# A change to a kernel

A Trainium2 kernel in raw Bass. Each change is traced through the code before it is run; then its result is given, and at the end why.

## The inputs

From the reference program:

~~~python
D_MODEL = 1024
BATCH = 1
SEQ = 512
DEPTH = 1
EPS = 1e-6
D_FF = 4 * D_MODEL
M_HEADS = 4
M_DV = D_MODEL // 8
M_DQK = M_DV // 2
M_CONV = 5
M_CHUNK = 128
A_HEADS = 4
A_NOPE = D_MODEL // 8
A_ROPE = D_MODEL // 16
A_DV = D_MODEL // 8
A_DH = A_NOPE + A_ROPE
Q_LORA = D_MODEL // 4
KV_LORA = D_MODEL // 8
ROPE_THETA = 10000.0
Q_BLOCK = 128
M_QK_W = M_HEADS * M_DQK
M_V_W = M_HEADS * M_DV
N_GATES = 4 * M_HEADS
D_MIX = M_HEADS * M_DV + A_HEADS * A_DV
IN_WIDTHS = (M_QK_W, M_QK_W, M_V_W, M_V_W, N_GATES, Q_LORA, KV_LORA, A_ROPE)
D_IN = M_QK_W * 2 + M_V_W * 2 + N_GATES + Q_LORA + KV_LORA + A_ROPE
MIX_WIDTH = D_MODEL
RET_HEADS = 4
RET_DK = MIX_WIDTH // (2 * RET_HEADS)
RET_DV = MIX_WIDTH // (2 * RET_HEADS)
RET_WIDTH = RET_HEADS * RET_DV
RET_CHUNK = 128
DIFF_HEADS = 4
DIFF_DQK = MIX_WIDTH // (4 * DIFF_HEADS)
DIFF_DV = 2 * DIFF_DQK
DIFF_WIDTH = DIFF_HEADS * DIFF_DV
IN_COLS = sum(IN_SPLITS)
IN_OFFSETS = [int(o) for o in np.cumsum(IN_SPLITS)[:-1]]
def setup_inputs(seed=0):
    out = dict(first_inputs(seed))
    for name, value in second_inputs(seed + 1).items():
        if name != "x":
            out[name + "_2"] = value
    return out
def setup_inputs(seed=0):
    import zlib
    import numpy as np
    out = dict(_drawn_inputs(seed))
    spreads = {}
    factors = {'g_mix_norm': 3.108,
     'conv_b': 23.535,
     'g_mlstm_out': 4.918,
     'g_cq': 8.0,
     'g_ckv': 8.0,
     'g_q': 8.0,
     'g_k': 8.0,
     'norm_mix_g_2': 3.096,
     'diff_subln_g_2': 34.26,
     'norm_ffn_g_2': 22.719,
     'final_norm_g_2': 7.124,
     'g_ffn_norm': 3.625}
    for name, (base, spread) in spreads.items():
        noise = np.random.default_rng([zlib.crc32(name.encode()), seed]).standard_normal(out[name].shape)
        drawn = base * np.exp(spread * noise) if base else spread * noise
        out[name] = __import__('jax').numpy.asarray(drawn.astype(out[name].dtype))
    for name, factor in factors.items():
        out[name] = (out[name] * factor).astype(out[name].dtype)
    return out
~~~

## The kernel

This version passes the check below. Parts that the changes do not touch are left out, as marked.

~~~python
from contextlib import ExitStack
import numpy as np
import concourse.bass as bass
from concourse import mybir
F32 = mybir.dt.float32
BF16 = mybir.dt.bfloat16
U32 = mybir.dt.uint32
I32 = mybir.dt.int32
ALU = mybir.AluOpType
ACT = mybir.ActivationFunctionType
AX = mybir.AxisListType
P = 128
T = 512
NT = T // P
D = 1024
KD = D // P
EPS = 1e-6
H = 4
DQK = 64
# ... lines 20 to 22 left out
A_NOPE, A_ROPE = 128, 64
# ... lines 24 to 32 left out
P_HEADS = 8
TOPK = 16
N_KEYS = 128
LAMBDA_INIT = 0.2
CW = 512
FF_GROUPS = D_FF // CW
EX_GROUPS = N_KEYS // 4
RING = 4
CONSTS = {}
def constant_table():
# ... lines 43 to 59 left out
    at, cols = 0, []
# ... lines 61 to 65 left out
    return np.concatenate(cols, axis=1)
TABLE = constant_table()
# ... lines 68 to 74 left out
class Steps:
    def __init__(self, eng, sem):
        self.eng, self.sem, self.n = eng, sem, 0
    def did(self, instruction):
        instruction.then_inc(self.sem, 1)
        self.n += 1
    def wait(self):
        self.eng.wait_ge(self.sem, self.n)
def build(nc, ins, out):
    ctx = ExitStack()
    with ctx:
        def sbuf(name, shape, dt=F32):
            return ctx.enter_context(nc.sbuf_tensor(name, shape, dt))
        def sem(name):
            return ctx.enter_context(nc.semaphore(name))
        x_sb = sbuf("x_sb", [P, NT, D])
        consts = sbuf("consts", [P, TABLE.shape[1]])
        ring = sbuf("ring", [P, RING, 4096])
# ... lines 93 to 100 stand in the diff
            at, n = CONSTS[name]
            a = consts[:, at:at + n]
# ... lines 103 to 108 left out
        def part(base, at, *shape, dt=F32):
            n = 1
            for s in shape:
                n *= s
            words = n if dt is not BF16 else n // 2
            a = base[:, at:at + words]
            if dt is not F32:
                a = a.bitcast(dt)
            if len(shape) > 1:
                names = "abcd"[:len(shape)]
                a = a.rearrange("p (%s) -> p %s" % (" ".join(names), " ".join(names)),
                                **dict(zip(names, shape)))
            return a
# ... lines 122 to 236 left out
        HT = 16
# ... lines 238 to 242 left out
        TB = 32
        gate_block = [part(split_words, 0, P, TB), part(split_words, 4096, P, TB)]
        SELECTED, GATED, EARLY, PRE = 25, 16, 11, 12
        pre_rows = part(arena, 18432, 2, D)
        u_words = u_split[:, :, :].rearrange("p h n -> p (h n)")
        pre_split = u_words[:, 0:4 * D].rearrange("p (b h n) -> p b h n", b=2, h=2)
        pre_turned = u_words[:, 4 * D:8 * D].rearrange("p (b h k e) -> p b h k e", b=2, h=2, k=KD)
        gelu_pre = part(consts, 2 * P, 3, T)
# ... lines 251 to 260 stand in the diff
        turned_dram = nc.dram_tensor("turned_table", (PRE, P, 8 * D), BF16, kind="Internal").ap()
        gate_dram = nc.dram_tensor("gate_matrix", (P, T // TB, N_KEYS, TB), F32, kind="Internal").ap()
        x_in = [sem(f"x_in{t}") for t in range(NT)]
        const_in, small_in, mix_in = sem("const_in"), sem("small_in"), sem("mix_in")
        ring_in = [sem(f"ring_in{i}") for i in range(RING)]
# ... lines 266 to 270 left out
        w_hi, w_lo, w_used = sem("w_hi"), sem("w_lo"), sem("w_used")
# ... lines 272 to 286 left out
        ff_a, ff_relu, ff_hi, ff_lo, ff_b, ff_add = (sem(f"ff_{n}") for n in ("a", "relu", "hi", "lo", "b", "add"))
# ... lines 288 to 296 left out
            sem("gate_in"), sem("gate_exp"), sem("picks_ready"), sem("picks_turned"), sem("picks_out"))
        hot_keys, hot_hi_done, hot_lo_done, gate_mm, gate_out = (
# ... lines 299 to 306 stand in the diff
        u_across = [sem("u_across0"), sem("u_across1")]
        gelu_stored = [sem(f"gelu_stored{j}") for j in range(3)]
# ... lines 309 to 312 left out
        S_OUT, S_FF, S_IN2, S_OUT2, S_WQ, S_EX = 0, 2, 18, 25, 27, 31
# ... lines 314 to 328 left out
        def arrived(j4, rounds):
            return 16 * rounds + 16 + (16 if j4 == 0 else 0)
        def ring_chunk(j, cols=CW):
            return ring[:, j % RING, 0:KD * cols].rearrange("p (k n) -> p k n", k=KD)
        def chunk_here(eng, j):
            eng.wait_ge(ring_in[j % RING], 16 if j < RING else arrived(j % RING, j // RING))
        def high(s2, k):
            return split[:, s2, 0, :].rearrange("p (k n) -> p k n", k=k)
        def low(s2, k):
            return split[:, s2, 1, :].rearrange("p (k n) -> p k n", k=k)
        def pre_place(g):
            return g % RING, 9 + g // RING
        def u_place(g):
            return 2 + g % 2, (g + 12) // 2
        def v_place(s):
            return s % 2, 12 + s // 2
        def down_group(s):
            return s if s >= 2 * EARLY else (s // 2, EARLY + s // 2)[s % 2]
        def turned_pre(g):
            return ring[:, g % RING, :].bitcast(BF16).rearrange("p (j h k e) -> p h j k e", j=4, h=2, k=KD)
        def up_bank(m):
# ... lines 350 to 358 stand in the diff
        def turn_bank(stage, k):
            return (0, 1, 2, 3, 0, 1, 6, 7)[k] if stage == "mix2" else (0, 1, 4, 5)[k % 4]
        def gate_banks(k):
            return ps[:, 2 * (k % 2):2 * (k % 2) + 2, :].rearrange("p b (t n) -> p (b t) n", t=4)
        SMALLS = 26
        block = ctx.enter_context(nc.Block())
        @block.sync
        def _(sp):
            for t in range(NT):
                sp.dma_start(x_sb[:, t, :], ins["x"][0, t * P:(t + 1) * P, :]).then_inc(x_in[t], 16)
            sp.wait_ge(filled, 4)
            sp.dma_start(gains[:, G_MIX:G_MIX + KD], ins["g_mix_norm"][0].rearrange("(p k) -> p k", k=KD)).then_inc(mix_in, 16)
            sp.dma_start(consts[:, :], ins["table"]).then_inc(const_in, 16)
            w_in = ins["w_in"][0].rearrange("(p k) n -> p k n", k=KD)
            for p, c in enumerate(Z_ORDER):
                n = z_width(c)
                sp.dma_start(ring_chunk(p, n), w_in[:, :, c * CW:c * CW + n]).then_inc(ring_in[p], 16)
# ... lines 376 to 471 left out
            def load_u(g):
                load_rows(peer_u, g, u_place(g)[0])
            def load_v(s):
                load_rows(peer_v, down_group(s), v_place(s)[0])
# ... lines 476 to 479 left out
            def load_gates(s):
                sp.dma_start(gates[:, s % 2, :, :, :], gate_dram[:, :, bass.ds(down_group(s) * 4, 4), :]).then_inc(gates_in[s % 2], 16)
            def load_gelu(g):
                for j in range(3):
                    sp.wait_ge(gelu_stored[j], 16 * ((4 * (g + 1) - j + 2) // 3))
                sp.dma_start(gelu_back, gelu_dram[:, g, :, :]).then_inc(gelu_in, 16)
# ... lines 486 to 489 left out
            def turn_rows(half):
                for h in range(2):
                    sp.dma_start_transpose(turned_u[:, h, 2 * half:2 * half + 2, :, :].rearrange("p j k e -> p (j k) e"),
                                           u_split[:, h, half * 2 * D:(half + 1) * 2 * D]).then_inc(u_across[half], 16)
# ... lines 494 to 504 left out
            for g in range(RING, 10):
                sp.wait_ge(ex_a, 4 * (g - RING) + 4)
                load_turned(g)
            for n in range(16):
                store_gates(n)
                if n in (3, 7):
                    g = 10 + n // 4
                    sp.wait_ge(ex_a, 4 * (g - RING) + 4)
                    load_turned(g)
                if n == 11:
                    sp.wait_ge(ex_a, 4 * 9)
# ... lines 516 to 521 left out
            sp.wait_ge(ex_a, 4 * 10)
            load_v(1)
            sp.wait_ge(ex_a, 4 * 11)
            load_u(12)
# ... lines 526 to 566 stand in the diff
                sp.wait_ge(out_ready, t + 1)
                sp.dma_start(out[0, t * P:(t + 1) * P, :], out_rows[:, t, :]).then_inc(out_stored, 16)
            sp.wait_ge(out_stored, 16 * NT)
        @block.gpsimd
        def _(pool):
# ... lines 572 to 609 left out
            for q in range(4):
                cols = slice(q * 1024, (q + 1) * 1024)
# ... lines 612 to 641 left out
            def split_low_quarters(s):
                pool.wait_ge(w_hi, s + 1)
                for q in range(4):
                    cols = slice(q * 1024, (q + 1) * 1024)
                    low_done = pool.tensor_tensor(split[:, s % 2, 1, cols], ring[:, (s + 5) % RING, cols], split[:, s % 2, 0, cols], ALU.subtract)
# ... lines 647 to 684 left out
            def sums(t):
                if t >= 2:
                    pool.wait_ge(picks_top, 2 * t - 2)
                four = [P, P_HEADS, TOPK, TOPK]
                pool.tensor_tensor(cand[:, t % 2, :, :, :], top_v[:, t, 0::2, :].unsqueeze(3).to_broadcast(four),
                                   top_v[:, t, 1::2, :].unsqueeze(2).to_broadcast(four), ALU.add).then_inc(cands, 1)
# ... lines 691 to 717 stand in the diff
        def _(act):
            own = Steps(act, own_a)
            squares = Steps(act, ssq_done)
            def sum_squares(src, spare, column):
# ... lines 722 to 728 left out
            for k in range(KD):
                act.wait_ge(turned, k + 1)
                act.activation(hT[:, k, :], bank(k % 2), ACT.Copy, scale=gains[:, G_MIX + k:G_MIX + k + 1]).then_inc(turned_hi, 1)
# ... lines 732 to 772 left out
            for i, b in enumerate((0, 1, 4)):
                act.wait_ge(turned, TURN["latent"] + i + 1)
                dst, gain = (cqT[:, i, :], G_CQ + i) if i < 2 else (ckvT, G_CKV)
# ... lines 776 to 944 left out
            def early_gelu(m):
# ... lines 946 to 950 left out
                act.dma_start(gelu_dram[:, m // 4, m % 4, :], gelu_pre[:, m % 3, :]).then_inc(gelu_stored[m % 3], 16)
            def gate_step(n):
# ... lines 953 to 956 left out
                act.activation(gate_block[n // 4 % 2][:, :, at:at + HB].rearrange("p n t -> p t n"),
                               gate_banks(n), ACT.Copy).then_inc(gate_out, 1)
# ... lines 959 to 969 left out
            def u_high(g, slot, rounds):
                act.wait_ge(ring_in[slot], arrived(slot, rounds))
                if not isinstance(g, int) or g > EARLY + 1:
# ... lines 973 to 1039 stand in the diff
            def turn(n, dst_bank, src):
                for t in range(NT):
                    mm = pe.transpose(bank(dst_bank)[:, t * P:(t + 1) * P], src(t), ident)
# ... lines 1043 to 1245 left out
            def three_pass(dst, hi, lo, w_hi_, w_lo_, steps, turning=None, low_pass=None):
                terms = [(a, b, k) for a, b in ((hi, w_hi_), (hi, w_lo_), (lo, w_hi_)) for k in range(steps)]
                for n, (a, b, k) in enumerate(terms):
                    if turning is not None and n < steps:
                        pe.wait_ge(turned_hi, TURN[turning] + k + 1)
                    if turning is not None and n // steps == low_pass:
                        pe.wait_ge(turned_lo, TURN_LO[turning] + k + 1)
                    mm = pe.matmul(dst, a(k), b(k), start=n == 0, stop=n == len(terms) - 1)
                return mm
# ... lines 1255 to 1382 left out
            def ret_value(h):
# ... lines 1384 to 1388 left out
                for c in range(NC):
                    dst = bank(5)[:, c * P:(c + 1) * P]
# ... lines 1391 to 1436 left out
            def half_query(n):
# ... lines 1438 to 1441 left out
                wh, wl = high(s % 2, KD), low(s % 2, KD)
# ... lines 1443 to 1468 left out
            def up_begins(g, j):
                if isinstance(g, int) and g < PRE:
                    if j == 0:
                        slot, rounds = pre_place(g)
# ... lines 1473 to 1480 stand in the diff
                for n, (a, b) in enumerate(terms):
                    mm = pe.matmul(up_bank(j), a, b, start=n == 0, stop=n == len(terms) - 1)
                mm.then_inc(ex_a, 1)
            def expert_up(g):
                for j in range(4):
                    up_tile(g, j)
            def gate_step(n):
# ... lines 1488 to 1490 left out
                for t in range(HB):
                    h, a, b = HB * n // HT % HOTS, (HB * n % HT + t) // 2, t % 2
                    dst = gate_banks(n)[:, t, :]
# ... lines 1494 to 1507 left out
            for m in range(SELECTED, SELECTED + GATED):
                up_begins(m // 4, m % 4)
                terms = up_terms(m // 4, m % 4)
                for q in range(4):
                    gate_step(4 * (m - SELECTED) + q)
                    for n in range(6 * q, 6 * q + 6):
                        mm = pe.matmul(up_bank(m), *terms[n], start=n == 0, stop=n == len(terms) - 1)
# ... lines 1515 to 1545 stand in the diff
            dve.wait_ge(rstd_done, 1)
            for t in range(NT):
                dve.tensor_scalar(xn1[:, t, :], x_sb[:, t, :], rstd[:, t:t + 1], None, ALU.mult).then_inc(xn_done, 1)
# ... lines 1549 to 1620 left out
            def running_max():
                own.wait()
                for i in range(NC):
# ... lines 1624 to 1630 left out
                    if i < NC - 1:
                        for d in range(2):
                            c = i if d == 0 else NC - 1 - i
                            last = c * P + (P - 1 if d == 0 else 0)
# ... lines 1635 to 2026 left out
            four = [P, P_HEADS, TOPK, TOPK]
# ... lines 2028 to 2056 left out
            dve.tensor_tensor(gateT[:, 1, :], bank(2), gateT[:, 0, :], ALU.subtract).then_inc(picks_out, 1)
            dve.wait_ge(picks_out, 3)
            four = [P, HT // 2, P, 2]
            numbers = iota2.unsqueeze(1).to_broadcast(four)
            for k in range(T // HT):
# ... lines 2062 to 2065 left out
                    dve.tensor_tensor(hot_2[:, h, :, :, :], numbers, by_token(keyT[:, 1, :]), ALU.is_equal).then_inc(hot_keys, 1)
                    dve.tensor_tensor(hot_1[:, h, :, :, :], numbers, by_token(keyT[:, 0, :]), ALU.is_equal).then_inc(hot_keys, 1)
                    dve.wait_ge(hot_keys, 2 * k + 1)
# ... lines 2069 to 2117 stand in the diff
                dve.scalar_tensor_tensor(out_rows[:, t, :], x_sb[:, t, :], rstd[:, t:t + 1], out_gain, ALU.mult, ALU.mult).then_inc(out_ready, 1)
            for t in range(NT):
                add_one(31, 2 * t)
                add_one(31, 2 * t + 1)
# ... lines 2122 to 2140 left out
~~~

## The check

Each version is built for the chip and then run in the instruction-level simulator with its race detector on. The run must end, and the outputs must be finite and agree with the reference within bounds. A version can fail by a data race, a semaphore race, a deadlock, NaN or inf, wrong values, a read of memory that it has not written, or a refusal by the build. The simulator fills memory that was never written with NaN and refuses most reads of bytes that still belong to an earlier tile. The race detector takes semaphore waits and drains, with what follows from them, as order. Queue order serves between TensorE's matmuls and transposes, except in the row-tile case below; on another engine it does not order a compute instruction's write after an earlier compute instruction's read, whatever the distance. It also counts as data races, when nothing orders them, two engines on one PSUM bank and 32-partition quadrant, reads included; two matmuls from different row tiles of one tiling mode into one bank and quadrant; and two Pool instructions in which different Q7 cores both read or both write the same 16 partitions, the cores being counted from each operand's start partition. A wait on an engine's compute instruction covers its earlier compute instructions. Most reads of SBUF or PSUM bytes last written under another tensor's name are refused, padding included.

## Change 1, to the kernel above

~~~diff
--- before.py
+++ after.py
@@ -93,8 +93,8 @@
         split = sbuf("split", [P, 2, 2, 4096], BF16)
         arena = sbuf("arena", [P, 20480])
         gains = sbuf("gains", [P, 64])
-        small = sbuf("small", [P, 640])
-        bcast = sbuf("bcast", [P, 656])
+        small = sbuf("small", [P, 624])
+        bcast = sbuf("bcast", [P, 1024])
         u_split = sbuf("u_split", [P, 2, 4096], BF16)
         ps = ctx.enter_context(nc.psum_tensor("ps", [P, 8, 512], F32))
         def const(name, **dims):
@@ -251,10 +251,17 @@
         gelu_back = part(arena, 8192, 4, T)
         gates = part(arena, 16384, 2, T // TB, 4, TB)
         turned_u = part(arena, 0, 2, 4, KD, P, dt=BF16)
-        gelu = part(arena, 10240, 2, T)
-        act_g = part(arena, 11264, 2, T)
-        ex_hi = part(arena, 12288, 2, 4, T, dt=BF16)
-        ex_lo = part(arena, 14336, 2, 4, T, dt=BF16)
+        whole_hi = part(arena, 10240, 4, T, dt=BF16)
+        whole_lo = part(arena, 11264, 4, T, dt=BF16)
+        part_hi = [part(arena, at, 7, 2, T // 2, dt=BF16) for at in (8192, 12288)]
+        part_lo = [part(arena, at + 1792, 7, 2, T // 2, dt=BF16) for at in (8192, 12288)]
+        last_hi = part(arena, 12288, 4, T, dt=BF16)
+        last_lo = part(arena, 13312, 4, T, dt=BF16)
+        sums_1 = [consts[:, 0:512], consts[:, 512:1024]]
+        sums_5 = [consts[:, 1024:1536], consts[:, 1536:2048]]
+        sums_6 = [bcast[:, 0:512], bcast[:, 512:1024]]
+        sums_7 = [small[:, 112:624], arena[:, 15872:16384]]
+        split_flat = split[:, :, :, :].rearrange("p s h n -> p (s h n)")
         out_gain = part(arena, 0, D)
         out_rows = part(arena, 4096, NT, D)
         gelu_dram = nc.dram_tensor("early_activations", (P, EARLY, 4, T), F32, kind="Internal").ap()
@@ -299,8 +306,10 @@
             sem("hot_keys"), sem("hot_hi_done"), sem("hot_lo_done"), sem("gate_mm"), sem("gate_out"))
         gate_stored = [sem("gate_stored0"), sem("gate_stored1")]
         gates_in = [sem("gates_in0"), sem("gates_in1")]
-        ex_a, ex_gelu, ex_mul, ex_hi_done, ex_lo_done, ex_b, ex_add = (
-            sem(n) for n in ("ex_a", "ex_gelu", "ex_mul", "ex_hi_done", "ex_lo_done", "ex_b", "ex_add"))
+        ex_a, ex_gelu, ex_mul, ex_b, ex_add = (sem(n) for n in ("ex_a", "ex_gelu", "ex_mul", "ex_b", "ex_add"))
+        whole_hi_done, whole_lo_done = sem("whole_hi_done"), sem("whole_lo_done")
+        part_hi_done, part_step, part_lo_done = sem("part_hi_done"), sem("part_step"), sem("part_lo_done")
+        v_hi, v_sums, v_lo = sem("v_hi"), sem("v_sums"), sem("v_lo")
         pre_hi, pre_lo = sem("pre_hi"), sem("pre_lo")
         pre_in, pre_across, pre_stored = ([sem(f"pre_{n}{b}") for b in range(2)] for n in ("in", "across", "stored"))
         u_split_hi, u_split_lo = sem("u_split_hi"), sem("u_split_lo")
@@ -350,9 +359,23 @@
             return bank((6, 7, 4, 5)[m % 4])
         def down_bank(b):
             return bank(b % 4)
-        def group_summed(eng, g):
-            if not isinstance(g, int) or g >= 2:
-                eng.wait_ge(ex_b, 8 * g - 7)
+        def outputs(s):
+            if not isinstance(s, int):
+                return 14 * s - 66
+            return 22 * (s // 2) + 8 * (s % 2) if s <= 2 * EARLY else 14 * s - 66
+        def down_summed(eng, s):
+            eng.wait_ge(ex_b, outputs(s + 1) + 1)
+        def product_summed(eng, s, i):
+            eng.wait_ge(ex_b, outputs(s) + (2 * i + 3))
+        def v_block(slot, e, c):
+            return ring[:, slot, :].rearrange("p (b e d) -> p e b d", b=2, e=2)[:, e, :, c * 512:(c + 1) * 512]
+        def part_place(i, h):
+            return split_flat[:, i * 2048 + h * 1024:i * 2048 + (h + 1) * 1024].rearrange("p (b d) -> p b d", b=2)
+        def half_place(c, h):
+            at = 8192 + c * 4096 + h * 2048
+            return split_flat[:, at:at + 2048].rearrange("p (j d) -> p j d", j=4)
+        def pair_banks(p):
+            return ps[:, (6, 4)[p]:(6, 4)[p] + 2, :].rearrange("p b (h t) -> p b h t", h=2)
         def z_place(n):
             p, r = divmod(n, 4)
             return (conv_in[:, r, 2:T + 2], v1[:, r, :], o1[:, r, :], tail[:, r, :])[Z_ORDER[p]]
@@ -526,41 +549,41 @@
             for i in range(EARLY):
                 g = EARLY + i
                 sp.wait_ge(ex_mul, 4 * (2 * i) + 4)
+                load_gates(2 * i + 2)
+                sp.wait_ge(whole_lo_done, 4 * i + 4)
                 if i + 1 < EARLY:
                     load_gelu(i + 1)
-                load_gates(2 * i + 2)
-                sp.wait_ge(w_lo, S_EX + 2 * i + 1)
+                sp.wait_ge(w_lo, S_EX + 2 * i + 2)
                 load_v(2 * i + 2)
                 if i == 0:
-                    sp.wait_ge(w_lo, S_EX + 2)
-                    load_v(3)
                     sp.wait_ge(ex_a, 4 * g + 4)
                     load_u(13)
-                    sp.wait_ge(ex_mul, 8)
-                    load_gates(3)
                 sp.wait_ge(u_split_lo, i + 1)
                 load_u(g + 3)
                 for half in range(2):
                     if i >= 1:
                         sp.wait_ge(ex_a, 4 * g + (2 * half + 2))
                     turn_rows(half)
-                if i >= 1:
-                    sp.wait_ge(w_lo, S_EX + 2 * i + 2)
+                sp.wait_ge(ex_mul, 4 * (2 * i + 1) + 4)
+                load_gates(2 * i + 3)
+                if i < EARLY - 1:
+                    sp.wait_ge(v_lo, 7 * i + 7)
                     load_v(2 * i + 3)
-                    sp.wait_ge(ex_mul, 4 * (2 * i + 1) + 4)
-                    load_gates(2 * i + 3)
-            for g in range(2 * EARLY, EX_GROUPS - 1):
-                sp.wait_ge(u_split_lo, g + 1 - EARLY)
-                if g + 3 < EX_GROUPS:
-                    load_u(g + 3)
-                for half in range(2):
-                    sp.wait_ge(ex_a, 4 * g + (2 * half + 2))
-                    turn_rows(half)
+            for g in range(2 * EARLY, EX_GROUPS):
+                if g < EX_GROUPS - 1:
+                    sp.wait_ge(u_split_lo, g + 1 - EARLY)
+                    if g + 3 < EX_GROUPS:
+                        load_u(g + 3)
+                    sp.wait_ge(ex_a, 4 * g + 2)
+                    turn_rows(0)
+                if g + 1 < EX_GROUPS:
+                    sp.wait_ge(v_lo, 7 * (g - 1 - EARLY))
+                    load_v(g + 1)
+                    sp.wait_ge(ex_a, 4 * g + 4)
+                    turn_rows(1)
                 if g + 2 < EX_GROUPS:
                     sp.wait_ge(ex_mul, 4 * g + 4)
                     load_gates(g + 2)
-                    sp.wait_ge(w_lo, g + (S_EX + 1))
-                    load_v(g + 2)
             sp.wait_ge(ex_a, 4 * EX_GROUPS)
             sp.dma_start(out_gain, ins["final_norm_g_2"].unsqueeze(0).to_broadcast([P, D])).then_inc(out_gain_in, 16)
             for t in range(NT):
@@ -691,27 +714,65 @@
             pool.wait_ge(key_tops, 2 * P_HEADS)
             for t in range(NT):
                 sums(t)
-            def v_low(s, slot, s2):
-                pool.wait_ge(w_hi, s + (S_EX + 1))
-                pool.tensor_tensor(split[:, s2, 1, :], ring[:, slot, :], split[:, s2, 0, :], ALU.subtract).then_inc(w_lo, 1)
+            def half_lows(i):
+                for c in range(2):
+                    pool.wait_ge(w_hi, S_EX + 2 * i + c + 1)
+                    for e in range(2):
+                        low_done = pool.tensor_tensor(half_place(c, 1)[:, e::2, :], v_block(0, e, c), half_place(c, 0)[:, e::2, :], ALU.subtract)
+                    low_done.then_inc(w_lo, 1)
             def u_low(g, slot):
                 pool.wait_ge(u_split_hi, g - EARLY)
-                pool.tensor_tensor(u_split[:, 1, :], ring[:, slot, :], u_split[:, 0, :], ALU.subtract).then_inc(u_split_lo, 1)
-            v_low(0, 0, 1)
-            v_low(1, 1, 0)
-            u_low(EARLY + 1, u_place(EARLY + 1)[0])
-            for i in range(1, EARLY):
-                v_low(2 * i, 0, 1)
+                for q in range(4):
+                    cols = slice(q * 1024, (q + 1) * 1024)
+                    low_done = pool.tensor_tensor(u_split[:, 1, cols], ring[:, slot, cols], u_split[:, 0, cols], ALU.subtract)
+                low_done.then_inc(u_split_lo, 1)
+            def block_low(l, n, i, block):
+                pool.wait_ge(v_hi, 7 * l + (n + 1))
+                pool.tensor_tensor(part_place(i, 1), block, part_place(i, 0), ALU.subtract).then_inc(v_lo, 1)
+            def first_blocks(l, slot):
+                b11, b12, b21, b22 = (v_block(slot, e, c) for e in range(2) for c in range(2))
+                block_low(l, 0, 0, b11)
+                pool.wait_ge(v_lo, 7 * l + 1)
+                pool.tensor_tensor(b11, b12, b11, ALU.subtract).then_inc(v_sums, 1)
+                block_low(l, 1, 2, b21)
+                pool.wait_ge(v_sums, 4 * l + 1)
+                pool.tensor_tensor(b12, b22, b12, ALU.subtract).then_inc(v_sums, 1)
+                block_low(l, 2, 1, b11)
+                pool.wait_ge(v_sums, 4 * l + 2)
+                block_low(l, 3, 3, b12)
+            def last_blocks(l, slot):
+                b11, b12, b21, b22 = (v_block(slot, e, c) for e in range(2) for c in range(2))
+                pool.wait_ge(v_hi, 7 * l + 3)
+                pool.wait_ge(v_lo, 7 * l + 3)
+                pool.tensor_tensor(b11, b22, b11, ALU.subtract).then_inc(v_sums, 1)
+                block_low(l, 4, 4, b22)
+                pool.wait_ge(v_sums, 4 * l + 3)
+                pool.tensor_tensor(b21, b11, b21, ALU.subtract).then_inc(v_sums, 1)
+                block_low(l, 5, 5, b11)
+                pool.wait_ge(v_sums, 4 * l + 4)
+                block_low(l, 6, 6, b21)
+            half_lows(0)
+            for i in range(EARLY):
+                first_blocks(i, 1)
+                if i >= 1:
+                    half_lows(i)
                 u_low(EARLY + 1 + i, u_place(EARLY + 1 + i)[0])
-                v_low(2 * i + 1, 1, 0)
+                last_blocks(i, 1)
+            u_low(23, 3)
+            first_blocks(11, 0)
             with pool.Fori(0, 4) as i:
-                u_low(2 * i + 23, 3)
-                v_low(2 * i + 22, 0, 1)
                 u_low(2 * i + 24, 2)
-                v_low(2 * i + 23, 1, 0)
-            u_low(31, 3)
-            v_low(30, 0, 1)
-            v_low(31, 1, 0)
+                last_blocks(2 * i + 11, 0)
+                first_blocks(2 * i + 12, 1)
+                u_low(2 * i + 25, 3)
+                last_blocks(2 * i + 12, 1)
+                first_blocks(2 * i + 13, 0)
+            last_blocks(19, 0)
+            pool.wait_ge(w_hi, S_EX + 2 * EARLY + 1)
+            for q in range(4):
+                cols = slice(q * 1024, (q + 1) * 1024)
+                low_done = pool.tensor_tensor(u_split[:, 1, cols], ring[:, 1, cols], u_split[:, 0, cols], ALU.subtract)
+            low_done.then_inc(w_lo, 1)
             for t in range(NT):
                 inverse_rms(1, D, 73 + t, t)
         @block.scalar
@@ -973,67 +1034,130 @@
                     for half in range(2):
                         act.wait_ge(u_across[half], 32 * g - 32 * (EARLY + 1))
                 act.activation(u_split[:, 0, :], ring[:, slot, :], ACT.Copy).then_inc(u_split_hi, 1)
-            def live_tiles(g, s, last):
-                group_summed(act, s)
-                for j in range(4):
-                    act.wait_ge(ex_a, 4 * g + (j + 1))
-                    if j >= 2:
-                        act.wait_ge(ex_mul, 4 * s + (j - 1))
-                    elif last is not None:
-                        act.wait_ge(ex_mul, 4 * last + (j + 3))
-                    act.activation(gelu[:, j % 2, :], up_bank(j), ACT.Gelu).then_inc(ex_gelu, 1)
-                    act.wait_ge(ex_mul, 4 * s + (j + 1))
-                    act.activation(ex_hi[:, s % 2, j, :], act_g[:, j % 2, :], ACT.Copy).then_inc(ex_hi_done, 1)
-            def steady_tiles(g, par):
-                group_summed(act, g)
-                for j in range(4):
-                    act.wait_ge(ex_a, 4 * g + (j + 1))
-                    act.wait_ge(ex_mul, 4 * g + max(j - 1, 0))
-                    act.activation(gelu[:, j % 2, :], up_bank(j), ACT.Gelu).then_inc(ex_gelu, 1)
-                    act.wait_ge(ex_mul, 4 * g + (j + 1))
-                    act.activation(ex_hi[:, par, j, :], act_g[:, j % 2, :], ACT.Copy).then_inc(ex_hi_done, 1)
-            def v_high(s, slot, rounds, s2):
+            def half_highs(i):
+                slot, rounds = v_place(2 * i)
                 act.wait_ge(ring_in[slot], arrived(slot, rounds))
-                group_summed(act, s)
-                act.activation(split[:, s2, 0, :], ring[:, slot, :], ACT.Copy).then_inc(w_hi, 1)
-            def stored_tiles(s):
-                group_summed(act, s)
-                for j in range(4):
-                    act.wait_ge(ex_mul, 4 * s + j + 1)
-                    act.activation(ex_hi[:, s % 2, j, :], act_g[:, j % 2, :], ACT.Copy).then_inc(ex_hi_done, 1)
+                for c in range(2):
+                    if i >= 1:
+                        product_summed(act, 2 * i - 1, 5 + c)
+                    src = ring[:, slot, :].rearrange("p (j d) -> p j d", j=4)[:, :, c * 512:(c + 1) * 512]
+                    act.activation(half_place(c, 0), src, ACT.Copy).then_inc(w_hi, 1)
+            def block_high(i, block):
+                act.activation(part_place(i, 0), block, ACT.Copy).then_inc(v_hi, 1)
+            def first_blocks(l, slot, rounds, past, between=None):
+                b11, b12, b21, b22 = (v_block(slot, e, c) for e in range(2) for c in range(2))
+                act.wait_ge(ring_in[slot], arrived(slot, rounds))
+                if past is not None:
+                    product_summed(act, past, 0)
+                block_high(0, b11)
+                if between is not None:
+                    between()
+                if past is not None:
+                    product_summed(act, past, 2)
+                block_high(2, b21)
+                act.wait_ge(v_sums, 4 * l + 1)
+                block_high(1, b11)
+                if past is not None:
+                    product_summed(act, past, 3)
+                act.wait_ge(v_sums, 4 * l + 2)
+                block_high(3, b12)
+            def fifth_sixth(l, slot, past):
+                b11, b12, b21, b22 = (v_block(slot, e, c) for e in range(2) for c in range(2))
+                if past is None:
+                    act.wait_ge(ex_b, outputs(2 * l) + 5)
+                else:
+                    product_summed(act, past, 5)
+                block_high(4, b22)
+                act.wait_ge(v_sums, 4 * l + 3)
+                block_high(5, b11)
+            def seventh(l, slot, past):
+                if past is None:
+                    down_summed(act, 2 * l)
+                else:
+                    down_summed(act, past)
+                act.wait_ge(v_sums, 4 * l + 4)
+                block_high(6, v_block(slot, 1, 0))
+            def live_gelu(g, j):
+                act.wait_ge(ex_a, 4 * g + (j + 1))
+                act.activation(up_bank(j), up_bank(j), ACT.Gelu).then_inc(ex_gelu, 1)
+            def part_high(s, l, buf, p):
+                act.wait_ge(ex_mul, 4 * s + (2 * p + 2))
+                four = pair_banks(p)
+                act.activation(part_hi[buf][:, 0:2, p, :], four[:, :, 0, :], ACT.Copy)
+                act.activation(part_hi[buf][:, 2, p, :], four[:, 1, 1, :], ACT.Copy).then_inc(part_hi_done, 1)
+            def part_sums_high(l, buf, p):
+                act.wait_ge(part_step, 8 * l + (4 * p + 4))
+                act.activation(part_hi[buf][:, 3:7, p, :].rearrange("p (b h) t -> p b h t", b=2), pair_banks(p), ACT.Copy).then_inc(part_hi_done, 1)
+            def stored_tile(i, j):
+                act.wait_ge(ex_mul, 8 * i + j + 1)
+                act.activation(whole_hi[:, j, :], gelu_back[:, j, :], ACT.Copy).then_inc(whole_hi_done, 1)
             early_gelu(SELECTED + GATED)
             for q in range(2):
                 act.wait_ge(gate_stored[q], 16 * 8)
             for b in range(2):
                 act.wait_ge(pre_stored[b], 32 * PRE)
-            v_high(0, *v_place(0), 1)
+            half_highs(0)
             for m in range(SELECTED + GATED + 1, 4 * EARLY):
                 early_gelu(m)
             for i in range(EARLY):
-                stored_tiles(2 * i)
-                if i == 0:
-                    v_high(1, *v_place(1), 0)
-                    live_tiles(EARLY, 1, None)
-                    u_high(EARLY + 1, *u_place(EARLY + 1))
-                else:
-                    v_high(2 * i, *v_place(2 * i), 1)
-                    u_high(EARLY + 1 + i, *u_place(EARLY + 1 + i))
-                    v_high(2 * i + 1, *v_place(2 * i + 1), 0)
-                    live_tiles(EARLY + i, 2 * i + 1, 2 * i - 1)
+                g, s = EARLY + i, 2 * i + 1
+                if i >= 1:
+                    down_summed(act, s - 3)
+                for j in range(4):
+                    stored_tile(i, j)
+                first_blocks(i, *v_place(s), s - 2 if i >= 1 else None)
+                if i >= 1:
+                    half_highs(i)
+                live_gelu(g, 0)
+                u_high(g + 1, *u_place(g + 1))
+                live_gelu(g, 1)
+                if i >= 1:
+                    down_summed(act, s - 2)
+                part_high(s, i, 1, 0)
+                part_sums_high(i, 1, 0)
+                live_gelu(g, 2)
+                live_gelu(g, 3)
+                part_high(s, i, 1, 1)
+                part_sums_high(i, 1, 1)
+                fifth_sixth(i, 1, None)
+                seventh(i, 1, None)
+            def live_step(g, l, buf, slot, rounds, block_six, u_next):
+                if u_next is not None:
+                    u_high(*u_next)
+                live_gelu(g, 0)
+                if block_six:
+                    fifth_sixth(l - 1, 1 - slot, g - 2)
+                live_gelu(g, 1)
+                if block_six:
+                    seventh(l - 1, 1 - slot, g - 2)
+                down_summed(act, g - 2)
+                part_high(g, l, buf, 0)
+                part_sums_high(l, buf, 0)
+                live_gelu(g, 2)
+                live_gelu(g, 3)
+                part_high(g, l, buf, 1)
+                first_blocks(l, slot, rounds, g - 1, lambda: part_sums_high(l, buf, 1))
+            live_step(22, 11, 0, 0, v_place(22)[1], False, (23, *u_place(23)))
             with act.Fori(0, 4) as i:
-                u_high(2 * i + 23, 3, i + 17)
-                steady_tiles(2 * i + 22, 0)
-                v_high(2 * i + 22, 0, i + 23, 1)
-                u_high(2 * i + 24, 2, i + 18)
-                steady_tiles(2 * i + 23, 1)
-                v_high(2 * i + 23, 1, i + 23, 0)
-            u_high(31, *u_place(31))
-            steady_tiles(30, 0)
-            v_high(30, *v_place(30), 1)
-            steady_tiles(31, 1)
-            v_high(31, *v_place(31), 0)
+                live_step(2 * i + 23, 2 * i + 12, 1, 1, i + 23, True, (2 * i + 24, 2, i + 18))
+                live_step(2 * i + 24, 2 * i + 13, 0, 0, i + 24, True, (2 * i + 25, 3, i + 18))
+            live_gelu(31, 0)
+            fifth_sixth(19, 0, 29)
+            live_gelu(31, 1)
+            seventh(19, 0, 29)
+            down_summed(act, 29)
+            for j in range(4):
+                if j >= 2:
+                    live_gelu(31, j)
+                act.wait_ge(ex_mul, 4 * 31 + j + 1)
+                act.activation(last_hi[:, j, :], up_bank(j), ACT.Copy).then_inc(whole_hi_done, 1)
+            slot, rounds = v_place(31)
+            act.wait_ge(ring_in[slot], arrived(slot, rounds))
+            for half in range(2):
+                act.wait_ge(u_across[half], 32 * (EX_GROUPS - EARLY - 1))
+            act.activation(u_split[:, 0, :], ring[:, slot, :], ACT.Copy).then_inc(w_hi, 1)
             for t in range(NT):
-                act.wait_ge(ex_add, 8 * (EX_GROUPS - 1) + 2 * t + 6)
+                act.wait_ge(ex_add, outputs(EX_GROUPS - 1) + 2 * t + 6)
                 sum_squares(x_sb[:, t, :], ps[:, 6:8, :].rearrange("p a b -> p (a b)"), t)
         @block.tensor
         def _(pe):
@@ -1473,8 +1597,11 @@
                         pe.wait_ge(ring_in[slot], arrived(slot, rounds))
                 elif j % 2 == 0:
                     pe.wait_ge(u_across[j // 2], 32 * g - 32 * (PRE - 1))
-                if not isinstance(g, int) or 4 * g + j >= 4:
-                    pe.wait_ge(ex_gelu, 4 * g + (j - 3))
+                if isinstance(g, int) and g <= EARLY:
+                    if 4 * g + j >= 4:
+                        pe.wait_ge(ex_gelu, 4 * g + (j - 3))
+                else:
+                    pe.wait_ge(part_lo_done, 2 * (g - EARLY) + (j // 2 - 1))
             def up_tile(g, j):
                 up_begins(g, j)
                 terms = up_terms(g, j)
@@ -1515,31 +1642,57 @@
                 mm.then_inc(ex_a, 1)
             for m in range(SELECTED + GATED, 4 * EARLY):
                 up_tile(m // 4, m % 4)
-            def expert_down(s, par, s2):
-                pe.wait_ge(w_hi, s + (S_EX + 1))
-                pe.wait_ge(w_lo, s + (S_EX + 1))
-                pe.wait_ge(ex_lo_done, 4 * s + 4)
-                wh, wl = high(s2, 4), low(s2, 4)
-                for b in range(8):
-                    t, c = divmod(b, 2)
+            def down_bank_free(s, n):
+                pe.wait_ge(ex_add, outputs(s) + (n + 1))
+            def whole_down(i):
+                s = 2 * i
+                pe.wait_ge(whole_lo_done, 4 * i + 4)
+                for n in range(8):
+                    c, t = divmod(n, 4)
+                    if t == 0:
+                        pe.wait_ge(w_lo, S_EX + 2 * i + c + 1)
+                    rows_ = slice(t * P, (t + 1) * P)
+                    down_bank_free(s, n)
+                    three_pass(down_bank(outputs(s) + n), lambda j: whole_hi[:, j, rows_], lambda j: whole_lo[:, j, rows_],
+                               lambda j: half_place(c, 0)[:, j, :], lambda j: half_place(c, 1)[:, j, :], 4).then_inc(ex_b, 1)
+            def seven_down(s, l, buf, first_bank):
+                pe.wait_ge(part_lo_done, 2 * l + 2)
+                for i, q in enumerate((0, 6, 1, 4, 5, 3, 2)):
+                    pe.wait_ge(v_lo, 7 * l + (1, 3, 3, 4, 5, 6, 7)[i])
+                    for r in range(2):
+                        rows_ = slice(r * P, (r + 1) * P)
+                        down_bank_free(s, 2 * i + r)
+                        three_pass(down_bank(first_bank + 2 * i + r), lambda j: part_hi[buf][:, q, j, rows_], lambda j: part_lo[buf][:, q, j, rows_],
+                                   lambda j: part_place(i, 0)[:, j, :], lambda j: part_place(i, 1)[:, j, :], 2).then_inc(ex_b, 1)
+            def last_down():
+                s = EX_GROUPS - 1
+                pe.wait_ge(whole_lo_done, 4 * EARLY + 4)
+                pe.wait_ge(w_lo, S_EX + 2 * EARLY + 1)
+                wh, wl = (u_split[:, h, :].rearrange("p (j d) -> p j d", j=4) for h in range(2))
+                for n in range(8):
+                    t, c = divmod(n, 2)
                     rows_, cols = slice(t * P, (t + 1) * P), slice(c * 512, (c + 1) * 512)
-                    pe.wait_ge(ex_add, 8 * s + (b + 1))
-                    three_pass(down_bank(b), lambda j: ex_hi[:, par, j, rows_], lambda j: ex_lo[:, par, j, rows_],
+                    down_bank_free(s, n)
+                    three_pass(down_bank(outputs(s) + n), lambda j: last_hi[:, j, rows_], lambda j: last_lo[:, j, rows_],
                                lambda j: wh[:, j, cols], lambda j: wl[:, j, cols], 4).then_inc(ex_b, 1)
             pe.sem_inc(ex_b, 1)
             for i in range(EARLY):
                 expert_up(EARLY + i)
                 if i == 0:
                     pe.wait_ge(gate_out, 16 * NT + 2)
-                expert_down(2 * i, 0, 1)
+                whole_down(i)
                 if i < EARLY - 1:
-                    expert_down(2 * i + 1, 1, 0)
-            with pe.Fori(0, 5) as i:
-                expert_up(2 * i + 22)
-                expert_down(2 * i + 21, 1, 0)
+                    seven_down(2 * i + 1, i, 1, outputs(2 * i + 1))
+            expert_up(22)
+            seven_down(21, 10, 1, outputs(21))
+            with pe.Fori(0, 4) as i:
                 expert_up(2 * i + 23)
-                expert_down(2 * i + 22, 0, 1)
-            expert_down(31, 1, 0)
+                seven_down(2 * i + 22, 2 * i + 11, 0, 2)
+                expert_up(2 * i + 24)
+                seven_down(2 * i + 23, 2 * i + 12, 1, 0)
+            expert_up(31)
+            seven_down(30, 19, 0, outputs(30))
+            last_down()
         @block.vector
         def _(dve):
             own = Steps(dve, own_v)
@@ -2069,49 +2222,117 @@
                     dve.tensor_tensor(hot_lo[:, h, :, :, :], hot_2[:, h, :, :, :], by_token(gateT[:, 1, :]), ALU.mult).then_inc(hot_lo_done, 1)
                     dve.tensor_tensor(hot_hi[:, h, :, :, :], hot_2[:, h, :, :, :], by_token(gateT[:, 0, :]), ALU.mult).then_inc(hot_hi_done, 1)
             def gate_times(activations, par, j):
-                dve.tensor_tensor(act_g[:, j % 2, :].rearrange("p (b t) -> p b t", t=TB), activations.rearrange("p (b t) -> p b t", t=TB),
-                                  gates[:, par, :, j, :], ALU.mult).then_inc(ex_mul, 1)
-            def low_part(s, par, j):
-                dve.wait_ge(ex_mul, 4 * s + (j + 1))
-                dve.wait_ge(ex_hi_done, 4 * s + (j + 1))
-                dve.tensor_tensor(ex_lo[:, par, j, :], act_g[:, j % 2, :], ex_hi[:, par, j, :], ALU.subtract).then_inc(ex_lo_done, 1)
-            def live_hidden(g, s, par, gate_loads):
-                dve.wait_ge(gates_in[par], gate_loads)
-                group_summed(dve, s)
-                for j in range(4):
-                    dve.wait_ge(ex_gelu, 4 * g + (j + 1))
-                    gate_times(gelu[:, j % 2, :], par, j)
-                    low_part(s, par, j)
-            def add_one(s, b):
-                t, c = divmod(b, 2)
-                dve.wait_ge(ex_b, 8 * s + (b + 2))
+                tiled = activations.rearrange("p (b t) -> p b t", t=TB)
+                dve.tensor_tensor(tiled, tiled, gates[:, par, :, j, :], ALU.mult).then_inc(ex_mul, 1)
+            def add_whole(s, n):
+                c, t = divmod(n, 4)
+                dve.wait_ge(ex_b, outputs(s) + n + 2)
                 dst = x_sb[:, t, c * 512:(c + 1) * 512]
-                dve.tensor_tensor(dst, down_bank(b), dst, ALU.add).then_inc(ex_add, 1)
-            def expert_add(s):
-                for b in range(8):
-                    add_one(s, b)
+                dve.tensor_tensor(dst, down_bank(outputs(s) + n), dst, ALU.add).then_inc(ex_add, 1)
+            def add_part(s, n, first_bank):
+                i, r = divmod(n, 2)
+                dve.wait_ge(ex_b, outputs(s) + (n + 2))
+                dst = (sums_1[r], sums_5[r], x_sb[:, r, 0:512], sums_7[r], x_sb[:, r, 512:1024], sums_6[r], x_sb[:, 2 + r, 0:512])[i]
+                src = down_bank(first_bank + n)
+                if isinstance(s, int) and s == 1 and i in (0, 1, 3, 5):
+                    dve.tensor_copy(dst, src).then_inc(ex_add, 1)
+                elif i == 6:
+                    dve.tensor_tensor(dst, dst, src, ALU.subtract).then_inc(ex_add, 1)
+                else:
+                    dve.tensor_tensor(dst, src, dst, ALU.add).then_inc(ex_add, 1)
             def stored_hidden(i):
                 s = 2 * i
                 dve.wait_ge(gates_in[0], 16 * (i + 1))
                 dve.wait_ge(gelu_in, 16 * (i + 1))
-                group_summed(dve, s)
+                past = [] if i == 0 else list(range(14))
                 for j in range(4):
                     gate_times(gelu_back[:, j, :], 0, j)
-                    if i >= 1:
-                        add_one(s - 1, 2 * j)
-                    low_part(s, 0, j)
-                    if i >= 1:
-                        add_one(s - 1, 2 * j + 1)
+                    for n in past[0:2]:
+                        add_part(s - 1, n, outputs(s - 1))
+                    dve.wait_ge(whole_hi_done, 4 * i + j + 1)
+                    dve.tensor_tensor(whole_lo[:, j, :], gelu_back[:, j, :], whole_hi[:, j, :], ALU.subtract).then_inc(whole_lo_done, 1)
+                    for n in past[2:4]:
+                        add_part(s - 1, n, outputs(s - 1))
+                    past = past[4:]
+            def part_gelu(s, g, par, j):
+                dve.wait_ge(ex_gelu, 4 * g + (j + 1))
+                gate_times(up_bank(j), par, j)
+            def part_lows(l, buf, p):
+                four = pair_banks(p)
+                dve.wait_ge(part_hi_done, 4 * l + (2 * p + 1))
+                dve.tensor_tensor(part_lo[buf][:, 0:2, p, :], four[:, :, 0, :], part_hi[buf][:, 0:2, p, :], ALU.subtract)
+                dve.tensor_tensor(part_lo[buf][:, 2, p, :], four[:, 1, 1, :], part_hi[buf][:, 2, p, :], ALU.subtract).then_inc(part_step, 1)
+            def part_adds(l, p):
+                four = pair_banks(p)
+                a11, a21, a12, a22 = four[:, 0, 0, :], four[:, 0, 1, :], four[:, 1, 0, :], four[:, 1, 1, :]
+                dve.wait_ge(part_step, 8 * l + (4 * p + 1))
+                dve.tensor_tensor(a22, a21, a22, ALU.add)
+                dve.tensor_tensor(a21, a11, a21, ALU.subtract).then_inc(part_step, 1)
+                dve.wait_ge(part_step, 8 * l + (4 * p + 2))
+                dve.tensor_tensor(a11, a22, a11, ALU.subtract).then_inc(part_step, 1)
+                dve.wait_ge(part_step, 8 * l + (4 * p + 3))
+                dve.tensor_tensor(a12, a12, a11, ALU.subtract).then_inc(part_step, 1)
+            def part_sums_lows(l, buf, p):
+                dve.wait_ge(part_hi_done, 4 * l + (2 * p + 2))
+                dve.tensor_tensor(part_lo[buf][:, 3:7, p, :].rearrange("p (b h) t -> p b h t", b=2), pair_banks(p),
+                                  part_hi[buf][:, 3:7, p, :].rearrange("p (b h) t -> p b h t", b=2), ALU.subtract).then_inc(part_lo_done, 1)
+            def live_hidden(g, s, l, buf, par, gate_loads, add, count):
+                dve.wait_ge(gates_in[par], gate_loads)
+                part_gelu(s, g, par, 0)
+                part_gelu(s, g, par, 1)
+                part_lows(l, buf, 0)
+                part_adds(l, 0)
+                part_sums_lows(l, buf, 0)
+                part_gelu(s, g, par, 2)
+                part_gelu(s, g, par, 3)
+                add(0)
+                part_lows(l, buf, 1)
+                add(1)
+                part_adds(l, 1)
+                add(2)
+                add(3)
+                part_sums_lows(l, buf, 1)
+                for n in range(4, count):
+                    add(n)
             dve.sem_inc(ex_add, 4)
+            for j in range(3):
+                dve.wait_ge(gelu_stored[j], 16 * ((4 * EARLY - j + 2) // 3))
             for i in range(EARLY):
                 stored_hidden(i)
-                live_hidden(EARLY + i, 2 * i + 1, 1, 16 * (i + 1))
-                expert_add(2 * i)
-            with dve.Fori(0, 5) as i:
-                live_hidden(2 * i + 22, 2 * i + 22, 0, i * 16 + 192)
-                expert_add(2 * i + 21)
-                live_hidden(2 * i + 23, 2 * i + 23, 1, i * 16 + 192)
-                expert_add(2 * i + 22)
+                live_hidden(EARLY + i, 2 * i + 1, i, 1, 1, 16 * (i + 1), lambda n: add_whole(2 * i, n), 8)
+            live_hidden(22, 22, 11, 0, 0, 192, lambda n: add_part(21, n, outputs(21)), 14)
+            with dve.Fori(0, 4) as i:
+                live_hidden(2 * i + 23, 2 * i + 23, 2 * i + 12, 1, 1, i * 16 + 192, lambda n: add_part(2 * i + 22, n, 2), 14)
+                live_hidden(2 * i + 24, 2 * i + 24, 2 * i + 13, 0, 0, i * 16 + 208, lambda n: add_part(2 * i + 23, n, 0), 14)
+            dve.wait_ge(gates_in[1], 16 * 16)
+            for j in range(4):
+                part_gelu(31, 31, 1, j)
+                dve.wait_ge(whole_hi_done, 4 * EARLY + j + 1)
+                dve.tensor_tensor(last_lo[:, j, :], up_bank(j), last_hi[:, j, :], ALU.subtract).then_inc(whole_lo_done, 1)
+            for n in range(14):
+                add_part(30, n, outputs(30))
+            def add_to(dst, src):
+                own.wait()
+                own.did(dve.tensor_tensor(dst, dst, src, ALU.add))
+            def products_out(r):
+                add_to(sums_6[r], sums_1[r])
+                add_to(x_sb[:, r, 0:512], sums_1[r])
+                add_to(sums_7[r], sums_6[r])
+                add_to(x_sb[:, r, 512:1024], sums_6[r])
+                add_to(x_sb[:, 2 + r, 0:512], sums_7[r])
+                add_to(x_sb[:, 2 + r, 512:1024], sums_7[r])
+                add_to(x_sb[:, r, 512:1024], sums_5[r])
+                add_to(x_sb[:, 2 + r, 512:1024], sums_5[r])
+            def add_one(s, n):
+                t, c = divmod(n, 2)
+                if n == 0:
+                    products_out(0)
+                if n == 2:
+                    products_out(1)
+                own.wait()
+                dve.wait_ge(ex_b, outputs(s) + n + 2)
+                dst = x_sb[:, t, c * 512:(c + 1) * 512]
+                dve.tensor_tensor(dst, down_bank(outputs(s) + n), dst, ALU.add).then_inc(ex_add, 1)
             dve.wait_ge(out_gain_in, 16)
             def final_row(t):
                 dve.wait_ge(rstd_done, 24 + t)
~~~

### Trace

**Step 1. The diff in order.**
- SBUF: `small` 640 to 624 words, `bcast` 656 to 1024.
- Arena: `gelu`, `act_g`, `ex_hi`, `ex_lo` go. `whole_*`, `part_*`, `last_*` and running sums `sums_1/5/6/7` come, the sums lying in `consts`, `bcast`, `small` and `arena`.
- Semaphores: `ex_hi_done`, `ex_lo_done` go. `whole_hi_done`, `whole_lo_done`, `part_hi_done`, `part_step`, `part_lo_done`, `v_hi`, `v_sums`, `v_lo` come.
- Helpers: `outputs`, `down_summed`, `product_summed`, `v_block`, `part_place`, `half_place`, `pair_banks`.
- SP: loads regated on `v_lo`, `whole_lo_done`, `ex_mul`.
- Pool: low halves and weight-block sums in place in `ring`.
- ACT: gelu in place in PSUM banks 6, 7, 4, 5; block highs; hidden highs.
- PE: up tiles wait on `part_lo_done`; seven products of 2 tiles replace eight outputs.
- DVE: gate multiply in place, hidden sums in place in PSUM, product sums, final combination.

**Step 2. Space.** Printed tensors in bytes per partition: x_sb 16384, ring 65536, split 32768, arena 81920, gains 256, small 2496, bcast 4096, u_split 16384, which is 219840. `consts` has the width of `TABLE`, whose lines are left out. Growth is 368 - 16 = 352 words, 1408 bytes. At 2048 columns of `consts` the sum is 228032, under 229376 bytes of active SBUF. The total cannot be formed exactly, so no fault is claimed.

**Step 3. Output counts.** `outputs(0)` = 0, `outputs(1)` = 8, `outputs(2)` = 22, `outputs(3)` = 30, `outputs(21)` = 228. At s = 22, 22·11 = 242, and 14·22 - 66 = 242; both forms agree. `outputs(30)` = 354, `outputs(31)` = 368. PE starts `ex_b` at 1 and adds 8 for a whole group, 14 for seven products, so output n ends at `outputs(s) + n + 2`, which is what `add_part` and `add_whole` await. DVE starts `ex_add` at 4; `down_bank_free` waits for `outputs(s) + n + 1`, which means output n - 4 has been added, and four banks rotate. For s = 22, 242 mod 4 = 2, the `first_bank` of the loop; s = 23 starts at 256, bank 0. These counts are consistent.

**Step 4. SP and ring.** Could `load_v(3)` overwrite group 1's blocks too early? It waits `v_lo >= 7`, the end of `block_low(0, 6, 6, b21)`. That low waits `v_hi >= 7`, so ACT's last read of slot 1 is finished too. In the steady loop at g = 22, `load_v(23)` waits `7 * (22 - 1 - 11)` = 70. That is ten odd lists, l = 0 to 9, ending with s = 19. But slot 1 last held s = 21, l = 10, whose end is 77. Re-evaluating: 22 - 1 - 11 = 10, times 7 = 70. Is the slot of 23 the slot of 21? `v_place(23)` gives 23 % 2 = 1, and l = 10 uses slot 1 as well. However 21 is i = 10, and `down_group(21)` = 21, loaded for i = 9 through `load_v(2 * 9 + 3)`.

**Step 5. That count again.** The Pool loop `for i in range(EARLY)` uses l = 0 to 10, so l = 10 is finished only at `v_lo` = 77. The wait for 70 alone would not protect slot 1. At g = 22, though, the SP has also passed `ex_a >= 4 * 22 + 2` first. PE reaches up tile 22 only after `whole_down(10)`, while `seven_down(21, ...)` comes after `expert_up(22)`. PE tile 22's wait is `part_lo_done >= 2 * 11 - 1` or, for j = 2, `2 * 11`, which concerns hidden parts, not weights. `u_split_lo >= 22 - 10` = 12 is also awaited: it is made by `u_low(23, 3)`, which Pool issues after `last_blocks(10, 1)`. Since a wait on an engine's compute instruction covers its earlier compute instructions, Pool's reads of slot 1 are done. ACT's seventh block is covered because `block_low(10, 6, ...)` waits on `v_hi`. At g = 23, `load_v(24)` waits 77, slot 0, last holding s = 22, l = 11, ending at 84. `u_split_lo >= 13` is `u_low(24, 2)`, issued before `last_blocks(11, 0)`. That does not cover it. Does `first_blocks(11, 0)` alone read slot 0 by then? `last_blocks(11, 0)` still reads b22, b11 and b21 there.

**Step 6. Index of the second case.** `load_turned` and u rows aside, 24 goes to slot 0 at g = 23 with `sp.wait_ge(v_lo, 7 * (23 - 1 - 11))` = 77. Besides `u_split_lo`, SP waits there for `ex_a >= 4 * 23 + 2`. PE's `expert_up(23)` follows `seven_down(22 - 1 = 21, 10, ...)`, and `seven_down(22, 11, ...)` follows it. So at `ex_a` = 94, l = 11's last blocks need not be finished on either Pool or ACT. ACT runs `fifth_sixth(11, 0, 21)` inside `live_step(23, ...)` after `live_gelu(23, 0)`, and product 5 of group 21 precedes `expert_up(23)` on PE. `block_low(11, 4, 4, b22)` may still be pending when SP starts the load. This is a possible overlap, provided `load_rows`, whose body is left out, holds no wait of its own. It stays possible, not proven.

**Step 7. Pool in-place sums.** `block_low(l, 0, 0, b11)` reads b11, `wait_ge(v_lo, 7 * l + 1)`, then b11 is written. b12 is read by that sum, and `wait_ge(v_sums, 4 * l + 1)` stands before b12 is written. ACT's `block_high(0, b11)` is covered by `v_hi`. In `last_blocks`, b11 is rewritten after `v_hi` 3 and `v_lo` 3. Every write after a read has a wait here.

**Step 8. DVE hidden sums.** `pair_banks(0)` is banks 6 and 7, each cut in halves. The lines are:
`dve.wait_ge(part_step, 8 * l + (4 * p + 1))`
`dve.tensor_tensor(a22, a21, a22, ALU.add)`
`dve.tensor_tensor(a21, a11, a21, ALU.subtract).then_inc(part_step, 1)`.
For l = 0, p = 0 the wait is 1, met by `part_lows`. The first add reads a21, bank 6 columns 256 to 511. The second instruction writes those same columns. The add carries no increment and nothing stands between the two. Does the increment on the second close it? It fires after the second instruction and orders only what follows. Does queue order close it? The check says that on engines other than TensorE queue order does not order a write after an earlier read. The later two are guarded: a11 by `4 * p + 2`, a12 by `4 * p + 3`. So a21 is an unordered read and write, on the first live group and every later one.

**Step 9. The same operands.** a21 and a22 are both PSUM inputs of one VectorE instruction, as are a11 with a21, a22 with a11, and a12 with a11. The Trainium skill's PSUM page states that at most one tensor input may come from PSUM and that a second is read as zeros without an error. Read literally, the hidden sums lose an operand and the values go wrong. Since no error is reported, that would show only in the comparison at the end. Whether the builder refuses such operands is not shown.

**Step 10. Neighbours.** `part_lows` reads one PSUM and one SBUF operand; legal. PE's next write to banks 6, 7 waits `part_lo_done`. `part_high` waits `ex_mul` 2p + 2, so ACT and DVE alternate on a bank pair. `sums_*` are first written by `tensor_copy` at s = 1, before any add.

**Step 11. Weighing.** The a21 overwrite in `part_adds` is unguarded on every schedule and is met at the first live group, before the possible slot 0 reload. The double PSUM inputs also spoil values, or could be refused at build, but a run stops on the race first. Forecast: a data race.

Verdict before the run: it fails with a data race (chance of passing: 5 in 100).

### Result

The version was refused by the build.

~~~text
AssertionError: tensor_tensor: in0 and in1 cannot both be in PSUM; an instruction reads at most one non-scalar input from PSUM (copy one to SBUF first)
  line 1696, in build: @block.vector
  line 2302, in _: live_hidden(EARLY + i, 2 * i + 1, i, 1, 1, 16 * (i + 1), lambda n: add_whole(2 * i, n), 8)
  line 2284, in live_hidden: part_adds(l, 0)
  line 2269, in part_adds: dve.tensor_tensor(a22, a21, a22, ALU.add)
~~~

## Trying a fix

Step 9 found it: a21 and a22 of `part_adds(l, 0)` are in0 and in1, both in PSUM; three further lines repeat it. SBUF copies must supply one operand each, also closing step 8's overwrite. Step 6's wait is seven short, and the last sums lack an `ex_add` wait.

~~~diff
--- before.py
+++ after.py
@@ -256,4 +256,5 @@
         part_hi = [part(arena, at, 7, 2, T // 2, dt=BF16) for at in (8192, 12288)]
         part_lo = [part(arena, at + 1792, 7, 2, T // 2, dt=BF16) for at in (8192, 12288)]
+        part_words = [part(arena, at + 1792, 7, 2, P) for at in (8192, 12288)]
         last_hi = part(arena, 12288, 4, T, dt=BF16)
         last_lo = part(arena, 13312, 4, T, dt=BF16)
@@ -578,5 +579,5 @@
                     turn_rows(0)
                 if g + 1 < EX_GROUPS:
-                    sp.wait_ge(v_lo, 7 * (g - 1 - EARLY))
+                    sp.wait_ge(v_lo, 7 * (g - EARLY))
                     load_v(g + 1)
                     sp.wait_ge(ex_a, 4 * g + 4)
@@ -2262,15 +2263,19 @@
                 dve.wait_ge(part_hi_done, 4 * l + (2 * p + 1))
                 dve.tensor_tensor(part_lo[buf][:, 0:2, p, :], four[:, :, 0, :], part_hi[buf][:, 0:2, p, :], ALU.subtract)
-                dve.tensor_tensor(part_lo[buf][:, 2, p, :], four[:, 1, 1, :], part_hi[buf][:, 2, p, :], ALU.subtract).then_inc(part_step, 1)
-            def part_adds(l, p):
+                dve.tensor_tensor(part_lo[buf][:, 2, p, :], four[:, 1, 1, :], part_hi[buf][:, 2, p, :], ALU.subtract)
+            def part_adds(l, buf, p):
                 four = pair_banks(p)
-                a11, a21, a12, a22 = four[:, 0, 0, :], four[:, 0, 1, :], four[:, 1, 0, :], four[:, 1, 1, :]
+                a11, a21, a12, a22 = (four[:, b, h, :].rearrange("p (u t) -> p u t", u=2) for b in range(2) for h in range(2))
+                kept_21, kept_11 = part_words[buf][:, 3:5, p, :], part_words[buf][:, 5:7, p, :]
+                dve.tensor_copy(kept_21, a21)
+                dve.tensor_copy(kept_11, a11).then_inc(part_step, 1)
                 dve.wait_ge(part_step, 8 * l + (4 * p + 1))
-                dve.tensor_tensor(a22, a21, a22, ALU.add)
-                dve.tensor_tensor(a21, a11, a21, ALU.subtract).then_inc(part_step, 1)
+                dve.tensor_tensor(a22, a22, kept_21, ALU.add)
+                dve.tensor_tensor(a21, a11, kept_21, ALU.subtract).then_inc(part_step, 1)
                 dve.wait_ge(part_step, 8 * l + (4 * p + 2))
-                dve.tensor_tensor(a11, a22, a11, ALU.subtract).then_inc(part_step, 1)
+                dve.tensor_tensor(kept_11, a22, kept_11, ALU.subtract).then_inc(part_step, 1)
                 dve.wait_ge(part_step, 8 * l + (4 * p + 3))
-                dve.tensor_tensor(a12, a12, a11, ALU.subtract).then_inc(part_step, 1)
+                dve.tensor_copy(a11, kept_11)
+                dve.tensor_tensor(a12, a12, kept_11, ALU.subtract).then_inc(part_step, 1)
             def part_sums_lows(l, buf, p):
                 dve.wait_ge(part_hi_done, 4 * l + (2 * p + 2))
@@ -2282,5 +2287,5 @@
                 part_gelu(s, g, par, 1)
                 part_lows(l, buf, 0)
-                part_adds(l, 0)
+                part_adds(l, buf, 0)
                 part_sums_lows(l, buf, 0)
                 part_gelu(s, g, par, 2)
@@ -2289,5 +2294,5 @@
                 part_lows(l, buf, 1)
                 add(1)
-                part_adds(l, 1)
+                part_adds(l, buf, 1)
                 add(2)
                 add(3)
@@ -2312,4 +2317,5 @@
             for n in range(14):
                 add_part(30, n, outputs(30))
+            dve.wait_ge(ex_add, outputs(EX_GROUPS - 1) + 4)
             def add_to(dst, src):
                 own.wait()
~~~

Each hidden sum now has one PSUM input. The copies fill rows 3 to 6 of `part_lo`, unwritten until `part_sums_lows`, so no space is added, and `part_step` still counts four per pair. Waiting for `7 * (g - EARLY)` frees the slot that `load_v(g + 1)` takes; it needs only up tiles already due. The new `ex_add` wait of 372 matches the increments. Left-out uses of `consts`, `small` and `bcast` remain the main risk. Chance of passing: 66 in 100.

The patched version passed the check.

The run confirms that the operand repair builds and the patched kernel passes in the simulator; it was not run on a chip. The patch cures the refusal and keeps the seven products, at the price of three copies per pair in `part_adds`. The `v_lo` and `ex_add` hunks had no run of their own. The first rests on the count of 84 against 77 and on `load_rows`, which is left out, holding no wait. The second rests on the check's rule: `add_part(30, 10)` reads and writes `sums_6[0]`, `products_out(0)` writes it again, and the `ex_b` wait of `add_part(30, 13)` covers the additions only up to output 9 of group 30.

## Why change 1 failed

The rule, in the message and on the Trainium skill's PSUM page, is that a VectorE instruction takes at most one tensor input from PSUM. Before the change there were no hidden sums: the gated hidden values lay in `act_g`, in SBUF, and the low part subtracted `ex_hi`, also in SBUF. The change multiplies in place in PSUM and adds sums in `part_adds` whose two inputs are both views of `ps`.

On a chip. The build refuses this version, so no program exists and nothing reaches a chip.

The trace in hindsight. Step 9 found the operands and the rule. It then left open "Whether the builder refuses such operands is not shown", and step 11 ranked the `a21` race first because "a run stops on the race first". That assumed a run takes place, as did step 9's "that would show only in the comparison at the end", which is false here because the build refuses the operands. The check's own text lists refusal by the build among the failures, and an operand rule readable from `pair_banks` and `part_adds` can be tested while the instruction is built, ahead of any race. Step 10 then cleared `part_lows` correctly.

The race of step 8 was never reached by a run. The patched version does not have it: only the copy into `kept_21` reads the old `a21` there, and the wait on `part_step` stands between that copy and the write to `a21`.

Step 6's possible overlap in slot 0 was not reached either. Its count of 77 at `g` = 23 is right. List 11 ends at 84, and neither `ex_a` at 94 nor `u_split_lo` at 13 covers its last blocks. Whether `load_rows` holds a further wait is not printed. The patched version waits for 84.

To carry over. When a change moves elementwise VectorE work in place into PSUM, resolve both tensor inputs of each VectorE instruction that takes two to their memories; a pointer scalar does not count. If both are in PSUM, rank the build's refusal ahead of any race or wrong value.
